# A change to a kernel

A Trainium2 kernel in Tile for eight cores. Each change is traced through the code before it is run; then its result is given, and at the end why.

## The inputs

From the reference program:

~~~python
D_MODEL = 1024
BATCH = 1
SEQ = 512
DEPTH = 1
CONV_DIM = 512
CONV_WIDTH = 3
N_HEADS = 16
N_KV_HEADS = 4
HEAD_DIM = 64
GROUP = N_HEADS // N_KV_HEADS
CMP_LEN = 32
CMP_STRIDE = 16
CMP_HIDDEN = 256
SEL_LEN = 64
SEL_TOP = 16
WINDOW = 512
Q_BLOCK = 64
N_NSA_BRANCHES = 3
D_FF = -(-8 * D_MODEL // (3 * 256)) * 256
EPS = 1e-6
Q_COLS = N_HEADS * HEAD_DIM
KV_COLS = N_KV_HEADS * HEAD_DIM
IN_SIZES = (CONV_DIM, CONV_DIM, CONV_DIM, Q_COLS,
            KV_COLS, KV_COLS, KV_COLS, KV_COLS, KV_COLS, KV_COLS,
            N_NSA_BRANCHES * N_HEADS, D_MODEL, D_MODEL)
IN_COLS = sum(IN_SIZES)
kernel_name = "hybrid_shortconv_nsa_gated_merge"
_drawn_inputs = setup_float32
def setup_float32(seed: int = 0) -> dict:
    key = jax.random.key(0)
    ks = jax.random.split(key, 20)
    L = DEPTH
    nrm = lambda k, shape, fan_in: jax.random.normal(k, shape, jnp.float32) * (fan_in ** -0.5)
    gain = lambda k, shape: 1.0 + 0.05 * jax.random.normal(k, shape, jnp.float32)
    return {
        "x": jax.random.normal(ks[0], (BATCH, SEQ, D_MODEL), jnp.float32),
        "w_in": nrm(ks[1], (L, D_MODEL, IN_COLS), D_MODEL),
        "conv_w": nrm(ks[2], (L, CONV_WIDTH, CONV_DIM), CONV_WIDTH),
        "w_conv_out": nrm(ks[3], (L, CONV_DIM, D_MODEL), CONV_DIM),
        "cmp_pos_k": 0.1 * jax.random.normal(ks[4], (L, CMP_LEN, HEAD_DIM), jnp.float32),
        "cmp_w1_k": nrm(ks[5], (L, CMP_LEN * HEAD_DIM, CMP_HIDDEN), CMP_LEN * HEAD_DIM),
        "cmp_w2_k": nrm(ks[6], (L, CMP_HIDDEN, HEAD_DIM), CMP_HIDDEN),
        "cmp_pos_v": 0.1 * jax.random.normal(ks[7], (L, CMP_LEN, HEAD_DIM), jnp.float32),
        "cmp_w1_v": nrm(ks[8], (L, CMP_LEN * HEAD_DIM, CMP_HIDDEN), CMP_LEN * HEAD_DIM),
        "cmp_w2_v": nrm(ks[9], (L, CMP_HIDDEN, HEAD_DIM), CMP_HIDDEN),
        "w_attn_out": nrm(ks[10], (L, Q_COLS, D_MODEL), Q_COLS),
        "w_o": nrm(ks[11], (L, D_MODEL, D_MODEL), D_MODEL),
        "g_mix": gain(ks[12], (L, D_MODEL)),
        "g_ffn": gain(ks[13], (L, D_MODEL)),
        "w_gate": nrm(ks[14], (L, D_MODEL, D_FF), D_MODEL),
        "w_up": nrm(ks[15], (L, D_MODEL, D_FF), D_MODEL),
        "w_down": nrm(ks[16], (L, D_FF, D_MODEL), D_FF),
        "g_final": gain(ks[17], (D_MODEL,)),
    }
def setup_float32(seed=0):
    import zlib
    import numpy as np
    out = dict(_drawn_inputs(seed))
    spreads = {}
    factors = {'cmp_pos_k': 32.685, 'cmp_pos_v': 3.527}
    for name, (base, spread) in spreads.items():
        noise = np.random.default_rng([zlib.crc32(name.encode()), seed]).standard_normal(out[name].shape)
        drawn = base * np.exp(spread * noise) if base else spread * noise
        out[name] = __import__('jax').numpy.asarray(drawn.astype(out[name].dtype))
    for name, factor in factors.items():
        out[name] = (out[name] * factor).astype(out[name].dtype)
    return out
def setup_inputs():
    return {k: jnp.asarray(v).astype(jnp.bfloat16) for k, v in setup_float32(0).items()}
~~~

## The kernel

This version passes the check below. Parts that the changes do not touch are left out, as marked.

~~~python
from concourse import mybir
import concourse.bass as bass
from concourse.libnrt import PhysicalAddress, get_dma_mask_from_physical, logical_to_physical_core_id
from concourse.masks import make_identity, make_causal_mask
ACT = mybir.ActivationFunctionType
ALU = mybir.AluOpType
AX = mybir.AxisListType
BF = mybir.dt.bfloat16
F32 = mybir.dt.float32
I32 = mybir.dt.int32
ALL8 = ("core_a", "core_b", "hbm")
G8 = [list(range(8))]
EPS = 1e-6
NEG = -1.0e30
def input_shard_spec():
    return {
        "w_gate": (None, None, ALL8),
        "w_up": (None, None, ALL8),
        "w_down": (None, ALL8, None),
    }
def kernel(tc, ins, outs):
    nc = tc.nc
# ... lines 23 to 25 left out
    PE, DVE, SC, GP, SP = nc.tensor, nc.vector, nc.scalar, nc.gpsimd, nc.sync
    pid = nc.partition_id()
    kvh = pid // 2
    with tc.sbuf_pool(name="cst", bufs=1) as C, tc.sbuf_pool(name="wk", bufs=2) as W, \
            tc.sbuf_pool(name="tiny", bufs=4) as T, \
            tc.psum_pool(name="p2", bufs=2) as P, tc.psum_pool(name="p1", bufs=1) as P1:
        def bank(tag, shape=(128, 512), dt=F32):
            return (P if tag in ("pp", "s", "st") else P1).tile(list(shape), dt, name="b_" + tag, tag=tag)
        gm = C.tile([8, 128], BF, name="gm")
        gf = C.tile([8, 128], BF, name="gf")
        pos = C.tile([32, 128], BF, name="pos")
        xtt = C.tile([128, 4, 1024], BF, name="xtt", tag="xt")
        xt = [xtt[:, t, :] for t in range(4)]
        def wload(dst, start, n):
            SP.dma_start(out=dst, in_=win[0, :, bass.ds(start, n)].rearrange("(k p) f -> p k f", p=128))
        wq = C.tile([128, 8, 128], BF, name="wq", tag="x_a")
        wkk = C.tile([128, 8, 128], BF, name="wkk", tag="x_b")
        wvg = C.tile([128, 8, 134], BF, name="wvg")
        wg48 = C.tile([128, 8, 48], BF, name="wg48")
        wcv = C.tile([128, 8, 128], BF, name="wcv", tag="x_c")
        wbhc = C.tile([128, 8, 192], BF, name="wbhc")
        wgc = C.tile([128, 8, 128], BF, name="wgc", tag="x_e")
        wga = C.tile([128, 8, 128], BF, name="wga", tag="x_f")
        w1 = [C.tile([128, 16, 256], BF, name=f"w1{n}", tag=f"w1{n}") for n in "kv"]
        w2 = [C.tile([128, 2, 64], BF, name=f"w2{n}") for n in "kv"]
        for t in range(3):
            SP.dma_start(out=xt[t], in_=x[0, 128 * t:128 * (t + 1), :])
        wload(wkk[:, :, 0:64], 3072 + kvh * 64, 64)
        wload(wkk[:, :, 64:128], 3584 + kvh * 64, 64)
        xn = C.tile([128, 512], BF, name="xn")
        rr0 = C.tile([128, 64], F32, name="rr0")
        R = C.tile([128, 8, 64], F32, name="R")
        cw = C.tile([64, 3], BF, name="cw")
        wco = C.tile([128, 4, 1024], BF, name="wco")
        xo = C.tile([128, 512], BF, name="xo")
        wao = C.tile([128, 8, 1024], BF, name="wao")
        wo = C.tile([128, 8, 1024], BF, name="wo")
        wg = C.tile([128, 8, 352], BF, name="wg")
        wu = C.tile([128, 8, 352], BF, name="wu")
        wd = C.tile([128, 3, 1024], BF, name="wd")
        gfin = C.tile([128, 256], BF, name="gfin")
        idn = C.tile([128, 128], BF, name="idn")
        warm = C.tile([128, 1], F32, name="warm")
        epst = C.tile([128, 1], F32, name="epst")
        onesf = C.tile([128, 128], F32, name="onesf")
        onesb = C.tile([128, 128], BF, name="onesb")
        one1 = C.tile([1, 1], F32, name="one1")
        cm = C.tile([128, 128], BF, name="cm")
        kaug = [C.tile([128, 512], BF, name=f"kaug{b}") for b in range(2)]
        qaug = [C.tile([128, 512], BF, name=f"qaug{h}") for h in range(2)]
        vaug = C.tile([128, 2, 4, 65], BF, name="vaug")
        mc = C.tile([128, 4, 32], F32, name="mc")
        vcb = C.tile([64, 128], BF, name="vcb")
        upad = C.tile([64, 514], BF, name="upad")
        quad = C.tile([128, 4, 32], F32, name="quad")
        pairf = C.tile([128, 64], F32, name="pairf")
        def periodic(ap, period, value):
            GP.memset(ap, 0.0)
            for o in range(0, 128, period):
                GP.affine_select(out=ap, in_=ap, compare_op=ALU.not_equal, fill=value, base=-o,
                                 pattern=[[0, n] for n in ap.shape[1:-1]] + [[-1, period]], channel_multiplier=1)
        gmT = C.tile([128, 8], F32, name="gmT")
        gfT = C.tile([128, 8], F32, name="gfT")
        posT = C.tile([128, 32], BF, name="posT")
        nT = C.tile([128, 8, 512], BF, name="nT", tag="big0")
        oT = C.tile([128, 8, 64], BF, name="oT")
        bcv = C.tile([64, 8, 64], BF, name="bcv")
        Gc = C.tile([128, 8, 64], BF, name="Gc")
        Ga = C.tile([128, 8, 64], BF, name="Ga")
        oA = C.tile([128, 8, 64], BF, name="oA")
        bA = C.tile([64, 8, 64], BF, name="bA")
        GcA = C.tile([128, 8, 64], BF, name="GcA")
        GaA = C.tile([128, 8, 64], BF, name="GaA")
        perm = lambda ap: ap.rearrange("p (t s a) -> p t s a", t=4, s=8)
        own = lambda ap: ap.rearrange("p s (t a) -> p t s a", t=4)
        def behind(tiles, ap):
            for t in tiles:
                DVE.tensor_copy(t, ap)
        with tc.manual_schedule(engines={mybir.EngineType.PE, mybir.EngineType.DVE, mybir.EngineType.Activation, mybir.EngineType.Pool, mybir.EngineType.SP}):
            with tc.collective(replica_groups=G8, shared_outs=[bA[:], GcA[:], oA[:], GaA[:], R[:]], sems=5) as cc:
                DVE.memset(epst[:], EPS)
                SC.activation(warm[:], epst[:], ACT.Sqrt)
                SC.dma_start(out=gm[:], in_=ins["g_mix"][0, :].rearrange("(k p) -> k p", p=128))
                apid = nc.scalar.partition_id()
                for hf in range(2):
                    SC.dma_start(out=xn[64 * hf:64 * hf + 64, :], in_=x[0, bass.ds(apid * 64, 64), 512 * hf:512 * hf + 512])
                SC.dma_start(out=xt[3], in_=x[0, 384:512, :])
                dumb = C.tile([128, 128], BF, name="dumb")
                DVE.memset(dumb[:], 0.0)
                DVE.memset(onesf[:], 1.0 / 1024)
                DVE.memset(onesb[:], 1.0 / 1024)
                DVE.memset(one1[:], 1.0)
                for b in range(2):
                    DVE.memset(qaug[b][64:128, :], 0.0)
# ... lines 120 to 123 left out
                dum = bank("o")
                def spin(n):
                    for _ in range(n):
                        PE.matmul(dum[:, 0:128], lhsT=dumb[:], rhs=dumb[:], start=True, stop=True)
                spin(18)
                pg = bank("m", (128, 64), BF)
                PE.transpose(pg[:, 0:8], gm[:], idn[0:8, 0:8])
                DVE.tensor_copy(gmT[:], pg[:, 0:8])
                spin(4)
                jk2 = C.tile([128, 512], BF, name="jk2")
                ssn = C.tile([128, 1], F32, name="ssn")
                dsn = C.tile([128, 64], F32, name="dsn")
                pss = bank("m", (128, 68))
                for t in range(4):
                    pt = [bank("pp", (128, 5, 128), BF), bank("s", (128, 3, 128), BF)]
                    for k in (0, 5, 1, 6, 2, 7, 3, 4):
                        PE.transpose(pt[k // 5][:, k % 5, :], xt[t][:, 128 * k:128 * k + 128], idn[:])
                    for k in range(5, 8):
                        SC.activation(nT[:, k, 128 * t:128 * t + 128], pt[1][:, k - 5, :], ACT.Copy, scale=gmT[:, k:k + 1])
                    DVE.tensor_tensor(nT[:, 0:5, 128 * t:128 * t + 128], pt[0][:], gmT[:, 0:5].unsqueeze(2).to_broadcast([128, 5, 128]), op=ALU.mult)
                    if t == 1:
                        SC.activation(jk2[:], xn[:], ACT.Square, accum_out=ssn[:])
                    elif t == 2:
                        DVE.tensor_scalar(dsn[:], pairf[:], ssn[:], None, op0=ALU.mult)
                        PE.matmul(pss[:, 0:64], lhsT=onesf[:], rhs=dsn[:], start=True, stop=True)
                        SC.activation(rr0[:], pss[:, 0:64], ACT.Sqrt, bias=epst[:])
                        DVE.reciprocal(rr0[:], rr0[:])
                        inc = cc.remote_dma_broadcast_einops(R[:], rr0[:], remote_sem=cc.sems[4], repeat="R p f -> S p R f")
                        cc.wait_inc(cc.sems[4], inc, acquire=[R[:]])
                        behind((wq[0:1, 0, 0:1],), rr0[0:1, 0:1])
                SC.activation(warm[:], epst[:], ACT.Exp)
                wload(wq[:], 1536 + pid * 128, 128)
                wload(wcv[:, :, 0:64], 2560 + kvh * 64, 64)
                wload(wcv[:, :, 64:128], 2816 + kvh * 64, 64)
                wload(wvg[:, :, 0:64], 3328 + kvh * 64, 64)
                wload(wvg[:, :, 64:128], 3840 + kvh * 64, 64)
                wload(wg48[:], 4096, 48)
                SP.dma_start(out=gf[:], in_=ins["g_ffn"][0, :].rearrange("(k p) -> k p", p=128))
                SP.dma_start(out=pos[0:16, :], in_=ins["cmp_pos_k"][0].rearrange("(j p) d -> j (p d)", p=2))
# ... lines 163 to 181 left out
                def load_wo(hf):
                    SP.dma_start(out=wo[:, 4 * hf:4 * hf + 4, :], in_=ins["w_o"][0, 512 * hf:512 * hf + 512, :].rearrange("(r p) f -> p r f", p=128))
# ... lines 184 to 192 left out
                def proj(w, m):
                    ps = bank("pp")
                    for k in range(8):
                        PE.matmul(ps[0:m, :], lhsT=w[:, k, :], rhs=nT[:, k, :], start=(k == 0), stop=(k == 7))
                    return ps
                def mul(out, a, b):
                    DVE.tensor_tensor(out, a, b, op=ALU.mult)
# ... lines 200 to 207 left out
                for t in range(4):
                    PE.matmul(prv[:, t:t + 1], lhsT=Rn[0:1, 128 * t:128 * t + 128], rhs=one1[:], start=True, stop=True)
                rv = C.tile([128, 4], F32, name="rv")
                rh = C.tile([128, 4], F32, name="rh")
                DVE.tensor_copy(rv[:], prv[:])
                DVE.tensor_scalar(rh[:], prv[:], 0.5, None, op0=ALU.mult)
                DVE.tensor_copy(wvg[:, :, 128:134].rearrange("p k (b h) -> p k b h", h=2),
                                wg48[:].rearrange("p k (b h) -> p k b h", h=16)[:, :, :, bass.ds(2 * pid, 2)])
                periodic(quad[:], 32, 1.0 / 1024)
                msum = C.tile([128, 2, 32], BF, name="msum")
                GP.memset(msum[:], 0.0)
                for t in range(2):
                    for r in range(8):
                        GP.affine_select(out=msum[:, t, 16 * t:16 * t + 16], in_=msum[:, t, 16 * t:16 * t + 16], compare_op=ALU.not_equal, fill=1.0,
                                         base=-16 * r, pattern=[[-1, 16]], channel_multiplier=1)
                R2 = C.tile([64, 512], F32, name="R2")
                GP.tensor_tensor(R2[:], Rn[0:64, :], Rn[0:64, :], op=ALU.mult)
                blk = [C.tile([128, 16, 32], BF, name=f"blk{n}") for n in "kv"]
                gat = C.tile([128, 4, 6], F32, name="gat")
                negm = [C.tile([128, 4, 2], BF, name=f"negm{h}") for h in range(2)]
                osum = C.tile([128, 4, 128], F32, name="osum")
                osb = C.tile([128, 4, 128], BF, name="osb")
                obc = C.tile([128, 4, 2, 64], F32, name="obc")
                kcm = C.tile([64, 32], BF, name="kcm")
                ge = C.tile([128, 4, 32], BF, name="ge")
                z = C.tile([128, 4, 32], F32, name="z")
                pce = C.tile([128, 4, 2, 32], BF, name="pce")
                ic = C.tile([128, 4, 2], F32, name="ic")
                def stage_cv():
                    ps = bank("pp")
                    for k in range(8):
                        PE.matmul(ps[:], lhsT=wcv[:, k, :], rhs=nT[:, k, :], start=(k == 0), stop=(k == 7))
                        yield
                    cvt = C.tile([128, 512], BF, name="cvt")
                    mul(cvt[:], ps[:], Rn)
                    for i in range(2):
                        src = cvt[64 * i:64 * i + 64, :]
                        for p in range(2):
                            for jj in range(2):
                                ap = src[:, 16 * jj:16 * jj + 496].rearrange("d (n j p) -> d j n p", j=8, p=2)[:, :, :, p]
                                (SC.copy if jj and i == 0 else GP.tensor_copy)(blk[i][64 * p:64 * p + 64, 8 * jj:8 * jj + 8, 0:31], ap)
                def stage_v():
                    for t2 in range(2):
                        pv = bank("mo"[t2], (128, 2, 134))
                        for t in range(2):
                            for k in range(8):
                                tt = 2 * t2 + t
                                PE.matmul(pv[:, t, :], lhsT=nT[:, k, 128 * tt:128 * tt + 128], rhs=wvg[:, k, :], start=(k == 0), stop=(k == 7))
                                if k % 4 == 3:
                                    yield
                        for t in range(2):
                            tt = 2 * t2 + t
                            SC.activation(vaug[:, :, tt, 0:64], pv[:, t, 0:128].rearrange("p (b d) -> p b d", b=2), ACT.Copy, scale=rv[:, tt:tt + 1])
                            SC.activation(gat[:, tt, :], pv[:, t, 128:134], ACT.Tanh, scale=rh[:, tt:tt + 1])
                    DVE.tensor_scalar(gat[:], gat[:], 0.5, 0.5, op0=ALU.mult, op1=ALU.add)
                cwf = C.tile([64, 3], F32, name="cwf")
                dcw = C.tile([64, 3, 64], BF, name="dcw")
                bA2 = C.tile([128, 4, 64], BF, name="bA2")
                hs = C.tile([128, 512], BF, name="hs")
                bs = C.tile([64, 512], BF, name="bs")
                u0 = C.tile([64, 512], F32, name="u0")
                def stage_h():
                    ph = bank("pp")
                    for k in range(8):
                        PE.matmul(ph[:], lhsT=wbhc[:, k, 0:128], rhs=nT[:, k, :], start=(k == 0), stop=(k == 7))
                        yield
                    SC.copy(hs[64:128, :], ph[64:128, :])
                    mul(bs[:], ph[0:64, :], Rn[0:64, :])
                    GP.tensor_copy(cwf[:], cw[:])
                    for k in range(3):
                        GP.tensor_scalar(dcw[:, k, :], idn[0:64, 0:64], cwf[:, k:k + 1], None, op0=ALU.mult)
                def stage_conv():
                    pc = bank("pp")
                    for k in range(8):
                        PE.matmul(pc[:], lhsT=wbhc[:, k, 64:192], rhs=nT[:, k, :], start=(k == 0), stop=(k == 7))
                        yield
                    mul(u0[:], pc[64:128, :], hs[64:128, :])
                    GP.tensor_tensor(upad[:, 2:514], u0[:], R2[:], op=ALU.mult)
                def stage_taps():
                    pcv = bank("pp")
                    for k in range(3):
                        PE.matmul(pcv[0:64, :], lhsT=dcw[:, k, :], rhs=upad[:, k:k + 512], start=(k == 0), stop=(k == 2))
                    yield
                    mul(own(bcv[:]), perm(pcv[0:64, :]), perm(bs[:]))
                    swap(0, bA, bcv)
                def stage_yconv():
                    b2 = bA[:].rearrange("p (j o) f -> p j o f", o=2)
                    for o in range(2):
                        DVE.tensor_copy(bA2[64 * o:64 * o + 64], b2[:, :, o])
                    for c in range(8):
                        for r in range(4):
                            PE.matmul(yc[:, c, :], lhsT=wco[:, r, 128 * c:128 * c + 128], rhs=bA2[:, r, :], start=(r == 0), stop=(r == 3))
                        if c % 2:
                            yield
                xoT = C.tile([128, 2, 4, 64], BF, name="xoT")
                def stage_xo():
                    pxo = bank("pp", (128, 4, 2, 64), BF)
                    for c in range(4):
                        PE.transpose(pxo[:, c].rearrange("p h i -> p (h i)"), xo[:, 128 * c:128 * c + 128], idn[:])
                    SC.copy(xoT[:].rearrange("p h c i -> p c h i"), pxo[:])
                    yield
                def stage_gate(w, dst, i, far):
                    ps = bank("pp")
                    for k in range(8):
                        PE.matmul(ps[:], lhsT=w[:, k, :], rhs=nT[:, k, :], start=(k == 0), stop=(k == 7))
                        yield
                    tg = W.tile([128, 512], F32, name="tg")
                    mul(tg[:], ps[:], Rn)
                    yield
                    SC.activation(tg[:], tg[:], ACT.Tanh, scale=0.5)
                    yield
                    DVE.tensor_scalar(own(dst[:]), perm(tg[:]), 0.5, 0.5, op0=ALU.mult, op1=ALU.add)
                    swap(i, far, dst)
                def stage_pos():
                    pg2 = bank("m", (128, 64), BF)
                    PE.transpose(pg2[:, 0:8], gf[:], idn[0:8, 0:8])
                    PE.transpose(pg2[:, 32:64], pos[:], idn[0:32, 0:32])
                    DVE.tensor_copy(gfT[:], pg2[:, 0:8])
                    DVE.tensor_copy(posT[:], pg2[:, 32:64])
                    for i in range(2):
                        GP.tensor_copy(blk[i][:, :, 31:32], posT[:, 16 * i:16 * i + 16].unsqueeze(2))
                    yield
                def stage_hid(i):
                    pc = bank("mo"[i], (128, 2, 32))
                    for hc in range(2):
                        for j in range(16):
                            PE.matmul(pc[:, hc, :], lhsT=w1[i][:, j, 128 * hc:128 * hc + 128], rhs=blk[i][:, j, :], start=(j == 0), stop=(j == 15))
                            if j % 8 == 7:
                                yield
                    pcb = T.tile([128, 2], F32, name="pcb")
                    DVE.tensor_copy(pcb[:], pc[:, :, 31])
                    DVE.tensor_tensor(z[:, 2 * i:2 * i + 2, :], pc[:], pcb[:].unsqueeze(2).to_broadcast([128, 2, 32]), op=ALU.add)
                def stage_gelu():
                    z2 = C.tile([128, 4, 32], F32, name="z2")
                    mul(z2[:], z[:], z[:])
                    DVE.tensor_scalar(z2[:], z2[:], 0.044715, 1.0, op0=ALU.mult, op1=ALU.add)
                    mul(z2[:], z2[:], z[:])
                    yield
                    yield
                    yield
                    th = C.tile([128, 4, 32], F32, name="th")
                    SC.activation(th[:], z2[:], ACT.Tanh, scale=0.7978845608028654)
                    yield
                    DVE.scalar_tensor_tensor(ge[:], in0=th[:], scalar=1.0, in1=z[:], op0=ALU.add, op1=ALU.mult)
                    ge2 = C.tile([128, 2, 2, 32], BF, name="ge2")
                    for d in range(2):
                        GP.tensor_copy(ge2[:, :, d, :], ge[:, 2:4, :])
                    yield
                    yield
                    pk = bank("m", (64, 128))
                    for hc in range(2):
                        PE.matmul(pk[:, 0:32], lhsT=w2[0][:, hc, :], rhs=ge[:, hc, :], start=(hc == 0), stop=(hc == 1))
                    for hc in range(2):
                        PE.matmul(pk[:, 64:128], lhsT=ge2[:, hc, :, :].rearrange("p a b -> p (a b)"), rhs=w2[1][:, hc, :], start=(hc == 0), stop=(hc == 1))
                    SC.activation(kcm[:], pk[:, 0:32], ACT.Copy, scale=0.5)
                    SC.activation(vcb[0:32, 0:64], pk[0:32, 64:128], ACT.Copy, scale=0.5)
                    SC.activation(vcb[32:64, 64:128], pk[32:64, 64:128], ACT.Copy, scale=0.5)
                    yield
                    yield
                def stage_cscore():
                    sc = bank("o", (128, 4, 2, 32))
                    for t in range(4):
                        for h in range(2):
                            PE.matmul(sc[:, t, h, :], lhsT=qaug[h][0:64, 128 * t:128 * t + 128], rhs=kcm[:], start=True, stop=True)
                    yield
                    sm = C.tile([128, 4, 2, 32], F32, name="sm")
                    DVE.tensor_tensor(sm[:], sc[:], mc[:].unsqueeze(2).to_broadcast([128, 4, 2, 32]), op=ALU.add)
                    mx = C.tile([128, 4, 2], F32, name="mxc")
                    DVE.tensor_reduce(mx[:], sm[:], axis=AX.X, op=ALU.max)
                    DVE.tensor_scalar(mx[:], mx[:], -1.0e20, None, op0=ALU.max)
                    DVE.tensor_tensor(sm[:], sm[:], mx[:].unsqueeze(3).to_broadcast([128, 4, 2, 32]), op=ALU.subtract)
                    yield
                    yield
                    yield
                    SC.activation(pce[:], sm[:], ACT.Exp, scale=0.125)
                    yield
                    pct = bank("m", (64, 512), BF)
                    for t in range(4):
                        PE.transpose(pct[:, 128 * t:128 * t + 128], pce[:, t].rearrange("p h n -> p (h n)"), idn[:])
                    dc = C.tile([128, 4, 2], F32, name="dc")
                    DVE.tensor_reduce(dc[:], pce[:], axis=AX.X, op=ALU.add)
                    DVE.tensor_scalar(ic[:], dc[:], 1e-30, None, op0=ALU.max)
                    DVE.reciprocal(ic[:], ic[:])
                    mul(ic[:], ic[:], gat[:, :, 0:2])
                    yield
                    pcs = C.tile([64, 512], BF, name="pcs")
                    SC.copy(pcs[:], pct[:])
                    yield
                    yield
                    oc = bank("o", (128, 4, 2, 64))
                    for t in range(4):
                        PE.matmul(oc[:, t].rearrange("p h d -> p (h d)"), lhsT=pcs[:, 128 * t:128 * t + 128], rhs=vcb[:], start=True, stop=True)
                    yield
                    mul(obc[:], oc[:], ic[:].unsqueeze(3).to_broadcast([128, 4, 2, 64]))
                    yield
                def both(a, b):
                    live = [iter(a), iter(b)]
                    while live:
                        for g in list(live):
                            try:
                                next(g)
                            except StopIteration:
                                live.remove(g)
                                continue
                            yield
                def chain(*gs):
                    for g in gs:
                        yield from g
                def splice(g, n, h):
                    g = iter(g)
                    for _ in range(n):
                        next(g)
                        yield
                    yield from h
                    yield from g
                def row_max(h, nf, hook=None):
                    mt = T.tile([128, 4, 2], F32, name="mt")
                    for t in range(4):
                        n = 128 * (t + 1)
                        nb = 2 if t < 2 else 1
                        for b0 in range(0, 2, nb):
                            s = bank("s", (128, nb, 512 // nb))
                            for bi in range(nb):
                                PE.matmul(s[:, bi, 0:n], lhsT=qaug[h][:, n - 128:n], rhs=kaug[b0 + bi][:, 0:n], start=True, stop=False)
                                PE.matmul(s[:, bi, n - 128:n], lhsT=idn[:], rhs=cm[:], start=False, stop=True)
                            DVE.tensor_reduce(mt[:, t, b0:b0 + nb], s[:, :, 0:n], axis=AX.X, op=ALU.max)
                            fill(nf)
                        if t == 1 and hook:
                            hook()
                    DVE.tensor_scalar(negm[h][:], mt[:], -1.0, None, op0=ALU.mult)
                def put_max(h):
                    nm = bank("s", (66, 512), BF)
                    for t in range(4):
                        PE.transpose(nm[64:66, 128 * t:128 * t + 128], negm[h][:, t, :], idn[:])
                    SC.copy(qaug[h][64:66, :], nm[64:66, :])
                def scores(h, b, fills):
                    pts = []
                    for j in range(4):
                        st = bank("st")
                        n = 512 - 128 * j
                        PE.matmul(st[:, 0:n], lhsT=kaug[b][:, 128 * j:128 * j + 128], rhs=qaug[h][:, 128 * j:512], start=True, stop=True)
                        pt = W.tile([128, 512], BF, name=f"pt{j}")
                        SC.activation(pt[:, 0:n], st[:, 0:n], ACT.Exp, scale=0.125)
                        GP.affine_select(out=pt[:, 0:128], in_=pt[:, 0:128], compare_op=ALU.is_ge, fill=0.0, base=0, pattern=[[1, 128]], channel_multiplier=-1)
                        pts.append(pt)
                        fill(fills[j])
                    return pts
                def weigh(h, b, pts):
                    o = bank("s", (128, 4, 65))
                    for t in range(4):
                        for j in range(t + 1):
                            PE.matmul(o[:, t, :], lhsT=pts[j][:, 128 * (t - j):128 * (t - j) + 128], rhs=vaug[:, b, j, :], start=(j == 0), stop=(j == t))
                    ir = T.tile([128, 4], F32, name="ir")
                    DVE.tensor_scalar(ir[:], o[:, :, 64], 1e-30, None, op0=ALU.max)
                    DVE.reciprocal(ir[:], ir[:])
                    mul(ir[:], ir[:], gat[:, :, 2 * (b + 1) + h])
                    irb = ir[:].unsqueeze(2).to_broadcast([128, 4, 64])
                    hsl = slice(64 * h, 64 * h + 64)
                    if b == 0:
                        mul(osum[:, :, hsl], o[:, :, 0:64], irb)
                    else:
                        ob = W.tile([128, 4, 64], F32, name="ob")
                        mul(ob[:], o[:, :, 0:64], irb)
                        (DVE if h else GP).tensor_tensor((osb if h else osum)[:, :, hsl], osum[:, :, hsl], ob[:], op=ALU.add)
                def swap(i, d, s):
                    inc = cc.remote_dma_broadcast_einops(d[:], s[:], remote_sem=cc.sems[i], rearrange="R p S f -> S p R f")
                    cc.wait_inc(cc.sems[i], inc, acquire=[d[:]])
                work = chain(stage_cv(), stage_v(), stage_pos(),
                             both(chain(stage_h(), stage_conv(), splice(stage_gate(wgc, Gc, 1, GcA), 5, stage_taps()), stage_xo(), stage_gate(wga, Ga, 3, GaA)),
                                  chain(stage_hid(0), stage_hid(1), stage_gelu(), stage_cscore())))
                def fill(n):
                    for _ in range(n):
                        next(work, None)
                fill(8)
                row_max(0, 1)
                row_max(1, 2, lambda: put_max(0))
                p00 = scores(0, 0, (3, 4, 3, 3))
                put_max(1)
                p01 = scores(0, 1, (3, 4, 3, 3))
                weigh(0, 0, p00)
                p10 = scores(1, 0, (3, 4, 3, 3))
                weigh(0, 1, p01)
                p11 = scores(1, 1, (3, 4, 3, 3))
                weigh(1, 0, p10)
                GP.tensor_tensor(osum[:, :, 64:128], osum[:, :, 64:128], obc[:, :, 1, :], op=ALU.add)
                GP.tensor_tensor(osb[:, :, 0:64], osum[:, :, 0:64], obc[:, :, 0, :], op=ALU.add)
                weigh(1, 1, p11)
                yc = bank("pp", (128, 8, 64))
                m1 = C.tile([128, 8, 64], F32, name="m1", tag="x_a")
                fill(100)
                work = stage_yconv()
                fill(2)
                pot = bank("m", (128, 512), BF)
                for t in range(4):
                    PE.transpose(pot[:, 128 * t:128 * t + 128], osb[:, t, :], idn[:])
                DVE.tensor_copy(own(oT[:]), perm(pot[:]))
                swap(2, oA, oT)
                behind((wo[0:1, 4, 0:1], wg[0:1, 0, 0:1]), oT[0:1, 0, 0:1])
                load_wo(1)
                SP.dma_start(out=wg[:], in_=ins["w_gate"][0].rearrange("(k p) f -> p k f", p=128))
                fill(100)
                mul(m1[:], yc[:], GcA[:])
                SC.activation(warm[:], epst[:], ACT.Sqrt)
                dum = bank("o")
                spin(24)
            cols = ((0, 2), (2, 4), (4, 8))
            phT = [bank(tag, (128, b - a, 64)) for tag, (a, b) in zip(("m", "o", "st"), cols)]
            for p, (a, b) in zip(phT, cols):
                PE.matmul(p[:].rearrange("p c i -> p (c i)"), lhsT=idn[:], rhs=xoT[:].rearrange("p h c i -> p (h c) i")[:, a:b, :].rearrange("p c i -> p (c i)"), start=True, stop=False)
            mix = C.tile([128, 8, 64], BF, name="mix")
            m2 = C.tile([128, 8, 64], F32, name="m2", tag="x_b")
            for ch in range(4):
                ya = bank("s", (128, 2, 64))
                cs = slice(2 * ch, 2 * ch + 2)
                for c in range(2):
                    for r in range(8):
                        col = 128 * (2 * ch + c)
                        PE.matmul(ya[:, c, :], lhsT=wao[:, r, col:col + 128], rhs=oA[:, r, :], start=(r == 0), stop=(r == 7))
                mul(m2[:, cs, :], ya[:], GaA[:, cs, :])
                DVE.tensor_tensor(mix[:, cs, :], m1[:, cs, :], m2[:, cs, :], op=ALU.add)
            def out_proj(i, k0, k1):
                a, b = cols[i]
                for c in range(a, b):
                    for k in range(k0, k1):
                        PE.matmul(phT[i][:, c - a, :], lhsT=wo[:, k, 128 * c:128 * c + 128], rhs=mix[:, k, :], start=False, stop=(k == 7 and c == b - 1))
            for i, k0, k1 in ((0, 0, 6), (1, 0, 4), (0, 6, 8), (1, 4, 8), (2, 0, 8)):
                out_proj(i, k0, k1)
            gh = [C.tile([128, b - a, 64], BF, name=f"gh{i}") for i, (a, b) in enumerate(cols)]
            N2 = [C.tile([128, b - a, 8, 64], BF, name=f"N2{i}", tag=("w1k", "w1v", "N2c")[i]) for i, (a, b) in enumerate(cols)]
            rr = C.tile([128, 64], F32, name="rr")
            RR = C.tile([128, 8, 64], F32, name="RR", tag="x_c")
            rtok = C.tile([128, 4], F32, name="rtok")
            hT = [C.tile([128, 8, 64], BF, name=f"hT{i}") for i in range(2)]
            sqT = C.tile([128, 8, 64], BF, name="sqT")
            for i, (a, b) in enumerate(cols):
                mul(gh[i][:], phT[i][:], gfT[:, a:b].unsqueeze(2).to_broadcast([128, b - a, 64]))
                SC.activation(sqT[:, a:b], phT[i][:], ACT.Square)
            for i, (a, b) in enumerate(cols):
                SC.copy(hT[0][:, a:b], phT[i][:])
# ... lines 547 to 553 left out
            act = C.tile([128, 3, 512], BF, name="act")
            Dtt = C.tile([128, 4, 1024], BF, name="Dtt", tag="xt")
            RS = C.tile([128, 4, 1024], BF, name="RS")
            FA = C.tile([128, 4, 1024], BF, name="FA", tag="big0")
            FO = [C.tile([128, 256], BF, name=f"FO{i}") for i in range(3)]
# ... lines 559 to 561 left out
            def gate_up(i, j, g):
                w = wu if g else wg
                a, b = cols[i]
                if i == 0:
                    gps[j, g] = bank(gtag[3 * g + j])
                for k in range(a, b):
                    PE.matmul(gps[j, g][0:ms[j], :], lhsT=w[:, k, 128 * j:128 * j + ms[j]],
                              rhs=N2[i][:, k - a].rearrange("p r i -> p (r i)"), start=(k == 0), stop=(k == 7))
            with tc.collective(replica_groups=G8, shared_outs=[n[:] for n in N2] + [RR[:]], sems=4) as cc:
                for i in range(3):
                    i0 = cc.remote_dma_broadcast_einops(N2[i][:], gh[i][:], remote_sem=cc.sems[i], repeat="R p c f -> S p c R f")
                    cc.wait_inc(cc.sems[i], i0, acquire=[N2[i][:]])
                pss = bank("pp", (128, 64))
                for c in range(8):
                    PE.matmul(pss[:], lhsT=onesb[:], rhs=sqT[:, c, :], start=(c == 0), stop=(c == 7))
                SC.activation(rr[:], pss[:], ACT.Sqrt, bias=epst[:])
                DVE.reciprocal(rr[:], rr[:])
                SC.activation(warm[:], rr[:, 0:1], ACT.Silu)
                i2 = cc.remote_dma_broadcast_einops(RR[:], rr[:], remote_sem=cc.sems[3], repeat="R p f -> S p R f")
                cc.wait_inc(cc.sems[3], i2, acquire=[RR[:]])
                for i in range(2):
                    for j in range(3):
                        gate_up(i, j, 0)
            rrow = C.tile([1, 4, 8, 16], F32, name="rrow")
            GP.tensor_copy(rrow[:].rearrange("o t r a -> o r t a"), RR[0:1].rearrange("o r (t a) -> o r t a", t=4))
            GP.memset(FA[:], 0.0)
            pr = lambda ap: ap.rearrange("p (s t a) -> p s t a", s=8, t=4)
            sgs = []
            for j in range(3):
                m = ms[j]
                gate_up(2, j, 0)
                sg = C.tile([128, 512], F32, name=f"sg{j}")
                mul(sg[0:m, :], gps[j, 0][0:m, :], RR[0:m].rearrange("p r i -> p (r i)"))
                SC.activation(sg[0:m, :], sg[0:m, :], ACT.Silu)
                sgs.append(sg)
            for j in range(3):
                m = ms[j]
                for i in range(3):
                    gate_up(i, j, 1)
                if j == 1:
                    prt = bank("pp", (128, 4))
                    for t in range(4):
                        PE.matmul(prt[:, t:t + 1], lhsT=rrow[:, t].rearrange("o r a -> o (r a)"), rhs=one1[:], start=True, stop=True)
                    DVE.tensor_copy(rtok[:], prt[:])
                mul(act[0:m, j, :].rearrange("p (t s a) -> p s t a", t=4, s=8), pr(sgs[j][0:m, :]), pr(gps[j, 1][0:m, :]))
            SC.activation(warm[:], epst[:], ACT.Sqrt)
            pieces = ((0, 2), (2, 3), (3, 4))
            psf = [None] * 3
            def residual(p):
                psf[p] = bank(("pp", "pp", "s")[p], (128, 256))
                i0 = (0, 32, 32)[p]
                for half in range(2):
# ... lines 614 to 623 left out
            def keep(t):
                dst = Dtt[:, t].rearrange("p (h f) -> p h f", h=2)
                DVE.tensor_scalar(dst[:, 0], pd[t, 0][:], rtok[:, t:t + 1], None, op0=ALU.mult)
                SC.activation(dst[:, 1], pd[t, 1][:], ACT.Copy, scale=rtok[:, t:t + 1])
            orr = out[0].rearrange("(t q) f -> q t f", q=128)
            def total(p):
# ... lines 630 to 633 left out
                ssf = T.tile([128, 1], F32, name="ssf")
                SC.activation(jk2[:, 0:256], psf[p][:], ACT.Square, accum_out=ssf[:])
                return ssf
            def norm(p, ssf):
                psr = bank("st", (128, 1))
                PE.matmul(psr[:], lhsT=quad[:].rearrange("p c i -> p (c i)"), rhs=ssf[:], start=True, stop=True)
                rf = T.tile([128, 1], F32, name="rf")
# ... lines 641 to 644 left out
            with tc.collective(replica_groups=G8, shared_outs=[RS[:], FA[:]], sems=6) as cc:
                def spread(p):
                    a, b = pieces[p]
                    i0 = cc.remote_dma_broadcast_einops(RS[:, a:b], Dtt[:, a:b], remote_sem=cc.sems[p], rearrange="R (S a) t f -> S (R a) t f")
                    cc.wait_inc(cc.sems[p], i0, acquire=[RS[:, a:b]])
                def gather(p):
                    a, b = pieces[p]
                    for arm in tc.SwitchCoreId([mybir.EngineType.Pool]):
# ... lines 653 to 660 left out
                        if me == 0:
                            cc.wait_inc(cc.sems[3 + p], sum(bin(m).count("1") for m in masks), acquire=[FA[:, a:b]])
                residual(0)
                residual(1)
# ... lines 665 to 690 left out
~~~

## The check

Each version is built for the chip and then run in the instruction-level simulator with its race detector on. The run must end, and the outputs must be finite and agree with the reference within bounds. A version can fail by a data race, a semaphore race, a deadlock, NaN or inf, wrong values, a read of memory that it has not written, or a refusal by the build. The simulator fills memory that was never written with NaN and refuses most reads of bytes that still belong to an earlier tile. Tile gives a tile its slot at its first write; tiles of one tag take their slots in the order in which the code first writes them, while other ready work may be reordered; a deadlock over slots is found when the kernel is built.

## Change 1, to the kernel above

~~~diff
--- before.py
+++ after.py
@@ -50,8 +50,6 @@
         w2 = [C.tile([128, 2, 64], BF, name=f"w2{n}") for n in "kv"]
         for t in range(3):
             SP.dma_start(out=xt[t], in_=x[0, 128 * t:128 * (t + 1), :])
-        wload(wkk[:, :, 0:64], 3072 + kvh * 64, 64)
-        wload(wkk[:, :, 64:128], 3584 + kvh * 64, 64)
         xn = C.tile([128, 512], BF, name="xn")
         rr0 = C.tile([128, 64], F32, name="rr0")
         R = C.tile([128, 8, 64], F32, name="R")
@@ -106,10 +104,13 @@
                 DVE.memset(epst[:], EPS)
                 SC.activation(warm[:], epst[:], ACT.Sqrt)
                 SC.dma_start(out=gm[:], in_=ins["g_mix"][0, :].rearrange("(k p) -> k p", p=128))
+                SC.dma_start(out=xt[3], in_=x[0, 384:512, :])
                 apid = nc.scalar.partition_id()
                 for hf in range(2):
                     SC.dma_start(out=xn[64 * hf:64 * hf + 64, :], in_=x[0, bass.ds(apid * 64, 64), 512 * hf:512 * hf + 512])
-                SC.dma_start(out=xt[3], in_=x[0, 384:512, :])
+                wload(wkk[:, :, 0:64], 3072 + kvh * 64, 64)
+                wload(wkk[:, :, 64:128], 3584 + kvh * 64, 64)
+                wload(wq[:], 1536 + pid * 128, 128)
                 dumb = C.tile([128, 128], BF, name="dumb")
                 DVE.memset(dumb[:], 0.0)
                 DVE.memset(onesf[:], 1.0 / 1024)
@@ -129,7 +130,6 @@
                 pg = bank("m", (128, 64), BF)
                 PE.transpose(pg[:, 0:8], gm[:], idn[0:8, 0:8])
                 DVE.tensor_copy(gmT[:], pg[:, 0:8])
-                spin(4)
                 jk2 = C.tile([128, 512], BF, name="jk2")
                 ssn = C.tile([128, 1], F32, name="ssn")
                 dsn = C.tile([128, 64], F32, name="dsn")
@@ -138,21 +138,22 @@
                     pt = [bank("pp", (128, 5, 128), BF), bank("s", (128, 3, 128), BF)]
                     for k in (0, 5, 1, 6, 2, 7, 3, 4):
                         PE.transpose(pt[k // 5][:, k % 5, :], xt[t][:, 128 * k:128 * k + 128], idn[:])
+                    if t == 2:
+                        SC.activation(jk2[:], xn[:], ACT.Square, accum_out=ssn[:])
+                        GP.tensor_scalar(dsn[:], pairf[:], ssn[:], None, op0=ALU.mult)
                     for k in range(5, 8):
                         SC.activation(nT[:, k, 128 * t:128 * t + 128], pt[1][:, k - 5, :], ACT.Copy, scale=gmT[:, k:k + 1])
                     DVE.tensor_tensor(nT[:, 0:5, 128 * t:128 * t + 128], pt[0][:], gmT[:, 0:5].unsqueeze(2).to_broadcast([128, 5, 128]), op=ALU.mult)
-                    if t == 1:
-                        SC.activation(jk2[:], xn[:], ACT.Square, accum_out=ssn[:])
-                    elif t == 2:
-                        DVE.tensor_scalar(dsn[:], pairf[:], ssn[:], None, op0=ALU.mult)
+                    if t:
+                        spin((0, 4, 8, 8)[t])
+                    if t == 3:
                         PE.matmul(pss[:, 0:64], lhsT=onesf[:], rhs=dsn[:], start=True, stop=True)
                         SC.activation(rr0[:], pss[:, 0:64], ACT.Sqrt, bias=epst[:])
                         DVE.reciprocal(rr0[:], rr0[:])
                         inc = cc.remote_dma_broadcast_einops(R[:], rr0[:], remote_sem=cc.sems[4], repeat="R p f -> S p R f")
                         cc.wait_inc(cc.sems[4], inc, acquire=[R[:]])
-                        behind((wq[0:1, 0, 0:1],), rr0[0:1, 0:1])
+                        behind((wcv[0:1, 0, 0:1],), rr0[0:1, 0:1])
                 SC.activation(warm[:], epst[:], ACT.Exp)
-                wload(wq[:], 1536 + pid * 128, 128)
                 wload(wcv[:, :, 0:64], 2560 + kvh * 64, 64)
                 wload(wcv[:, :, 64:128], 2816 + kvh * 64, 64)
                 wload(wvg[:, :, 0:64], 3328 + kvh * 64, 64)
@@ -214,6 +215,9 @@
                 DVE.tensor_copy(wvg[:, :, 128:134].rearrange("p k (b h) -> p k b h", h=2),
                                 wg48[:].rearrange("p k (b h) -> p k b h", h=16)[:, :, :, bass.ds(2 * pid, 2)])
                 periodic(quad[:], 32, 1.0 / 1024)
+                same = C.tile([16, 4, 16], F32, name="same")
+                GP.memset(same[:], 0.0)
+                GP.affine_select(out=same[:], in_=same[:], compare_op=ALU.not_equal, fill=1.0, base=0, pattern=[[0, 4], [-1, 16]], channel_multiplier=1)
                 msum = C.tile([128, 2, 32], BF, name="msum")
                 GP.memset(msum[:], 0.0)
                 for t in range(2):
@@ -291,9 +295,6 @@
                     mul(own(bcv[:]), perm(pcv[0:64, :]), perm(bs[:]))
                     swap(0, bA, bcv)
                 def stage_yconv():
-                    b2 = bA[:].rearrange("p (j o) f -> p j o f", o=2)
-                    for o in range(2):
-                        DVE.tensor_copy(bA2[64 * o:64 * o + 64], b2[:, :, o])
                     for c in range(8):
                         for r in range(4):
                             PE.matmul(yc[:, c, :], lhsT=wco[:, r, 128 * c:128 * c + 128], rhs=bA2[:, r, :], start=(r == 0), stop=(r == 3))
@@ -342,9 +343,8 @@
                     mul(z2[:], z[:], z[:])
                     DVE.tensor_scalar(z2[:], z2[:], 0.044715, 1.0, op0=ALU.mult, op1=ALU.add)
                     mul(z2[:], z2[:], z[:])
-                    yield
-                    yield
-                    yield
+                    for _ in range(5):
+                        yield
                     th = C.tile([128, 4, 32], F32, name="th")
                     SC.activation(th[:], z2[:], ACT.Tanh, scale=0.7978845608028654)
                     yield
@@ -352,8 +352,8 @@
                     ge2 = C.tile([128, 2, 2, 32], BF, name="ge2")
                     for d in range(2):
                         GP.tensor_copy(ge2[:, :, d, :], ge[:, 2:4, :])
-                    yield
-                    yield
+                    for _ in range(4):
+                        yield
                     pk = bank("m", (64, 128))
                     for hc in range(2):
                         PE.matmul(pk[:, 0:32], lhsT=w2[0][:, hc, :], rhs=ge[:, hc, :], start=(hc == 0), stop=(hc == 1))
@@ -380,6 +380,7 @@
                     yield
                     yield
                     SC.activation(pce[:], sm[:], ACT.Exp, scale=0.125)
+                    yield
                     yield
                     pct = bank("m", (64, 512), BF)
                     for t in range(4):
@@ -440,7 +441,7 @@
                     for t in range(4):
                         PE.transpose(nm[64:66, 128 * t:128 * t + 128], negm[h][:, t, :], idn[:])
                     SC.copy(qaug[h][64:66, :], nm[64:66, :])
-                def scores(h, b, fills):
+                def scores(h, b, fills, hook=None):
                     pts = []
                     for j in range(4):
                         st = bank("st")
@@ -451,6 +452,8 @@
                         GP.affine_select(out=pt[:, 0:128], in_=pt[:, 0:128], compare_op=ALU.is_ge, fill=0.0, base=0, pattern=[[1, 128]], channel_multiplier=-1)
                         pts.append(pt)
                         fill(fills[j])
+                        if j == 1 and hook:
+                            hook()
                     return pts
                 def weigh(h, b, pts):
                     o = bank("s", (128, 4, 65))
@@ -472,40 +475,46 @@
                 def swap(i, d, s):
                     inc = cc.remote_dma_broadcast_einops(d[:], s[:], remote_sem=cc.sems[i], rearrange="R p S f -> S p R f")
                     cc.wait_inc(cc.sems[i], inc, acquire=[d[:]])
+                ga = stage_gate(wga, Ga, 3, GaA)
                 work = chain(stage_cv(), stage_v(), stage_pos(),
-                             both(chain(stage_h(), stage_conv(), splice(stage_gate(wgc, Gc, 1, GcA), 5, stage_taps()), stage_xo(), stage_gate(wga, Ga, 3, GaA)),
-                                  chain(stage_hid(0), stage_hid(1), stage_gelu(), stage_cscore())))
+                             both(chain(stage_h(), stage_conv(), splice(stage_gate(wgc, Gc, 1, GcA), 5, stage_taps()), stage_xo()),
+                                  chain(stage_hid(0), stage_hid(1), stage_gelu(), stage_cscore())),
+                             (next(ga) for _ in range(8)))
                 def fill(n):
                     for _ in range(n):
                         next(work, None)
+                def partial():
+                    weigh(1, 0, p10)
                 fill(8)
                 row_max(0, 1)
                 row_max(1, 2, lambda: put_max(0))
                 p00 = scores(0, 0, (3, 4, 3, 3))
                 put_max(1)
-                p01 = scores(0, 1, (3, 4, 3, 3))
-                weigh(0, 0, p00)
-                p10 = scores(1, 0, (3, 4, 3, 3))
-                weigh(0, 1, p01)
-                p11 = scores(1, 1, (3, 4, 3, 3))
-                weigh(1, 0, p10)
+                p01 = scores(0, 1, (3, 4, 3, 3), lambda: weigh(0, 0, p00))
+                p10 = scores(1, 0, (3, 4, 3, 3), lambda: weigh(0, 1, p01))
+                p11 = scores(1, 1, (3, 4, 3, 3), partial)
+                fill(100)
                 GP.tensor_tensor(osum[:, :, 64:128], osum[:, :, 64:128], obc[:, :, 1, :], op=ALU.add)
                 GP.tensor_tensor(osb[:, :, 0:64], osum[:, :, 0:64], obc[:, :, 0, :], op=ALU.add)
+                bA_pairs = bA[:].rearrange("p (j o) f -> p j o f", o=2)
+                for o in range(2):
+                    DVE.tensor_copy(bA2[64 * o:64 * o + 64], bA_pairs[:, :, o])
                 weigh(1, 1, p11)
                 yc = bank("pp", (128, 8, 64))
                 m1 = C.tile([128, 8, 64], F32, name="m1", tag="x_a")
+                work = stage_yconv()
                 fill(100)
-                work = stage_yconv()
-                fill(2)
+                next(ga)
                 pot = bank("m", (128, 512), BF)
                 for t in range(4):
                     PE.transpose(pot[:, 128 * t:128 * t + 128], osb[:, t, :], idn[:])
                 DVE.tensor_copy(own(oT[:]), perm(pot[:]))
                 swap(2, oA, oT)
+                for _ in ga:
+                    pass
                 behind((wo[0:1, 4, 0:1], wg[0:1, 0, 0:1]), oT[0:1, 0, 0:1])
                 load_wo(1)
                 SP.dma_start(out=wg[:], in_=ins["w_gate"][0].rearrange("(k p) f -> p k f", p=128))
-                fill(100)
                 mul(m1[:], yc[:], GcA[:])
                 SC.activation(warm[:], epst[:], ACT.Sqrt)
                 dum = bank("o")
@@ -530,13 +539,15 @@
                 for c in range(a, b):
                     for k in range(k0, k1):
                         PE.matmul(phT[i][:, c - a, :], lhsT=wo[:, k, 128 * c:128 * c + 128], rhs=mix[:, k, :], start=False, stop=(k == 7 and c == b - 1))
-            for i, k0, k1 in ((0, 0, 6), (1, 0, 4), (0, 6, 8), (1, 4, 8), (2, 0, 8)):
+            for i, k0, k1 in ((0, 0, 4), (1, 0, 4), (2, 0, 2), (0, 4, 8), (1, 4, 8), (2, 2, 8)):
                 out_proj(i, k0, k1)
             gh = [C.tile([128, b - a, 64], BF, name=f"gh{i}") for i, (a, b) in enumerate(cols)]
             N2 = [C.tile([128, b - a, 8, 64], BF, name=f"N2{i}", tag=("w1k", "w1v", "N2c")[i]) for i, (a, b) in enumerate(cols)]
             rr = C.tile([128, 64], F32, name="rr")
             RR = C.tile([128, 8, 64], F32, name="RR", tag="x_c")
             rtok = C.tile([128, 4], F32, name="rtok")
+            r16 = C.tile([16, 4], F32, name="r16")
+            rsel = C.tile([16, 4, 16], F32, name="rsel")
             hT = [C.tile([128, 8, 64], BF, name=f"hT{i}") for i in range(2)]
             sqT = C.tile([128, 8, 64], BF, name="sqT")
             for i, (a, b) in enumerate(cols):
@@ -567,7 +578,7 @@
                 for k in range(a, b):
                     PE.matmul(gps[j, g][0:ms[j], :], lhsT=w[:, k, 128 * j:128 * j + ms[j]],
                               rhs=N2[i][:, k - a].rearrange("p r i -> p (r i)"), start=(k == 0), stop=(k == 7))
-            with tc.collective(replica_groups=G8, shared_outs=[n[:] for n in N2] + [RR[:]], sems=4) as cc:
+            with tc.collective(replica_groups=G8, shared_outs=[n[:] for n in N2] + [RR[:], rtok[:]], sems=5) as cc:
                 for i in range(3):
                     i0 = cc.remote_dma_broadcast_einops(N2[i][:], gh[i][:], remote_sem=cc.sems[i], repeat="R p c f -> S p c R f")
                     cc.wait_inc(cc.sems[i], i0, acquire=[N2[i][:]])
@@ -577,13 +588,15 @@
                 SC.activation(rr[:], pss[:], ACT.Sqrt, bias=epst[:])
                 DVE.reciprocal(rr[:], rr[:])
                 SC.activation(warm[:], rr[:, 0:1], ACT.Silu)
+                DVE.tensor_tensor(rsel[:], rr[0:16].rearrange("p (t a) -> p t a", t=4), same[:], op=ALU.mult)
+                DVE.tensor_reduce(r16[:], rsel[:], axis=AX.X, op=ALU.add)
                 i2 = cc.remote_dma_broadcast_einops(RR[:], rr[:], remote_sem=cc.sems[3], repeat="R p f -> S p R f")
                 cc.wait_inc(cc.sems[3], i2, acquire=[RR[:]])
+                i3 = cc.remote_dma_broadcast_einops(rtok[:], r16[:], remote_sem=cc.sems[4], repeat="R a t -> S (R a) t")
+                cc.wait_inc(cc.sems[4], i3, acquire=[rtok[:]])
                 for i in range(2):
                     for j in range(3):
                         gate_up(i, j, 0)
-            rrow = C.tile([1, 4, 8, 16], F32, name="rrow")
-            GP.tensor_copy(rrow[:].rearrange("o t r a -> o r t a"), RR[0:1].rearrange("o r (t a) -> o r t a", t=4))
             GP.memset(FA[:], 0.0)
             pr = lambda ap: ap.rearrange("p (s t a) -> p s t a", s=8, t=4)
             sgs = []
@@ -598,11 +611,6 @@
                 m = ms[j]
                 for i in range(3):
                     gate_up(i, j, 1)
-                if j == 1:
-                    prt = bank("pp", (128, 4))
-                    for t in range(4):
-                        PE.matmul(prt[:, t:t + 1], lhsT=rrow[:, t].rearrange("o r a -> o (r a)"), rhs=one1[:], start=True, stop=True)
-                    DVE.tensor_copy(rtok[:], prt[:])
                 mul(act[0:m, j, :].rearrange("p (t s a) -> p s t a", t=4, s=8), pr(sgs[j][0:m, :]), pr(gps[j, 1][0:m, :]))
             SC.activation(warm[:], epst[:], ACT.Sqrt)
             pieces = ((0, 2), (2, 3), (3, 4))
~~~

### Trace

1. Hunks in order.
 - The two `wkk` loads leave the head of the program.
 - They return on SP inside the collective, followed by the `wq` load; `xt[3]` moves ahead of `xn` on the ACT queue.
 - `spin(4)` goes; spins of 4, 8, 8 run at t = 1, 2, 3 into `dum` (tag "o").
 - The `Square` into `ssn` moves to t = 2, `dsn` moves from DVE to Pool, and the `pss`/`rr0`/`R` exchange moves to t = 3. `behind` now marks `wcv`.
 - New `same` [16,4,16] F32, built on Pool.
 - The `bA2` copies leave `stage_yconv` for the main line.
 - Extra yields in `stage_gelu` and `stage_cscore`.
 - `scores` gets a hook at j == 1, so `weigh` runs inside the next `scores`.
 - `ga` is driven by hand: eight steps in `work`, one `next`, then the rest; swap 3 now follows swap 2.
 - `out_proj` order changes.
 - New `r16`, `rsel`; `rtok` becomes a shared output with `cc.sems[4]`, sems=5; `rrow` and `prt` (tag "pp") go.

2. Does removing `behind` on `wq` lose a needed write or wait? `wload(wq[:], ...)` writes all of [128,8,128]. `wq` is the first tile of `x_a`, so nothing older holds the slot; the later holder is `m1`, written at `mul(m1[:], yc[:], GcA[:])`. For `wcv`, DVE writes one element from `rr0`, then two loads cover columns 0:64 and 64:128, so the marker is overwritten in tracked order. `behind` precedes `wload(wcv...)` in program order, and `rr0` does not depend on `wcv`. SP therefore waits on DVE and no loop forms.

3. The t loop by hand. At t = 0 no spin runs. At t = 1 `spin(4)` follows the transposes. At t = 2 ACT does `Square` from `xn`, and Pool runs `dsn = pairf * ssn`. Is that operand set legal on Pool? All are SBUF F32 and the scalar is a [128,1] pointer; PSUM, which the Trainium skill forbids to GpSimd, is not involved. `pairf` was already read at this place by DVE in the passing code, so its (left out) writer is earlier in the program, and the dependency on the new reader is tracked. At t = 3 PE runs 8 transposes, `spin(8)`, then `pss` from `dsn`, written a trip earlier. Between `dum = bank("o")` and the last spin the printed loop opens only "pp" and "s"; `pg` and `pss` are "m". `dum` thus keeps its slot, and only PE touches that bank. The spins use start=True and nothing reads them.

4. Fill counts decide which producers are emitted before the earlier `weigh`. `fill(8)` gives 8. `row_max(0,1)` makes 1+1+2+2 = 6 calls, reaching 14; `row_max(1,2)` adds 12, reaching 26. `stage_cv` has 8 yields and `stage_v` 8, so the final `gat` scaling is emitted on the 17th step. `scores(0,0)` reaches 39; the hook in `p01` fires at 46. `vaug` and `gat` are written well before `weigh(0,0)`.

5. Do the pt slots suffice? W has 2 slots per `pt{j}`. `p00` and `p01` fill both; `weigh(0,0)` runs after j = 1 of `p01`; `p10` starts later and takes `p00`'s slots. `weigh(0,1)` sits inside `p10`, before `p11` takes `p01`'s. `weigh(1,0)` runs inside `p11` and `weigh(1,1)` after it. The names exist: `p10` is assigned before `partial` is called. Tags "s" and "st" have two banks each, and the fill stages use only "pp", "m" and "o". No cycle appears: each `weigh` on PE waits for affine selects of an earlier `scores`, already queued on Pool.

6. Is `work` exhausted before `bA2` and `obc` are read? Branch one of `both`: 8 + 8 + (10 + 1) + 1 = 28 yields. Branch two: hidden 8, gelu 5+1+4+2 = 12, cscore 1+3+2+1+2+1+1 = 11, so 31. The sum is 8+8+1+59+8 = 84. Four scores of 13 bring 26 to 78, and `fill(100)` finishes the rest before the `osum` adds and before the `bA2` copies. `swap(0, bA, bcv)` is therefore emitted with its acquire before DVE reads `bA`. The two copies at o = 0, 1 cover all 128 partitions of `bA2`, as they did inside the stage.

7. `osum` order: `weigh(0,0)` writes 0:64, `weigh(0,1)` adds there, `weigh(1,0)` writes 64:128, Pool adds `obc`, and `weigh(1,1)` writes `osb[:, :, 64:128]`. Both halves of `osb` are whole before the `pot` transposes.

8. Stepping `ga`: eight nexts run k = 0..7, each stopping at the yield after its matmul, so no StopIteration escapes the generator expression. `next(ga)` does `mul(tg, ps, Rn)`; the closing loop does tanh, the sigmoid scaling and swap 3. Does "pp" hold? Order is gate-c `ps`, `pcv`, `pxo`, gate-a `ps`, `yc`. Gate-a `ps` takes the slot freed by gate-c's `mul(tg[:], ps[:], Rn)`. `yc` takes the one freed by `SC.copy(xoT...)`. Gate-a `ps` stays unread across the `yc` matmuls, in another bank, so neither waits for the other.

9. Queue loop? PE: `weigh(1,1)`, `yc`, `pot`. DVE: `bA2`, `weigh(1,1)` arithmetic, `tg`, `oT`. `yc` waits on `bA2`, which waits for a transfer each core issued earlier. `oT` waits for `pot`, whose inputs DVE has already produced. Swap 2 then swap 3 is the same order on every core with separate semaphores. `GaA` is acquired before `m2` reads it.

10. `out_proj`: for i = 0 and 1, k 0..3 then 4..7; for i = 2, k 0..1 then 2..7. Every k occurs once, the start is still the `idn` matmul, and `stop` falls on the last matmul of each group.

11. Does `rtok` keep its value? Formerly `rtok[16r+a, t] = RR[0, r, 16t+a]`. `same[p,t,a]` is 1 where p - a = 0, so `r16[a,t] = rr[a, 16t+a]`. `rr` comes from an all-equal `onesb` lhsT and so is the same on every partition. "R a t -> S (R a) t" puts rank R's rows at 16R+a: 8 × 16 = 128 partitions, all written. Values match. `sems[4]` is new within sems=5 and has one broadcast and one wait; `acquire=[rtok[:]]` precedes `keep`. `RR` is sent by every core before anyone waits for it.

12. Other operands: `rsel` and `r16` are F32 on DVE, partitions 0:16, innermost reduction. SBUF falls: `rrow` took 2048 bytes per partition, and the three new tiles hold 256 + 16 + 256 before padding. Losing `prt` removes one "pp" claim; `one1` still serves `prv`. The memset of `FA` still waits for `nT`'s release and precedes the third collective.

13. Left out, partly left out: the lines before `prv`, `gtag`, and the tail. The changed names needed there (`rtok`, `Rn`, `pairf`) keep their meaning.

14. Weighing: no printed line yields a fault. The riskiest new access is the remote write of `rtok` at rank-dependent partitions, closed by `cc.wait_inc(cc.sems[4], i3, acquire=[rtok[:]])`; next is the long-lived gate-a bank, closed by the two "pp" slots. The forecast is that the version passes.

Verdict before the run: it passes the check (chance of passing: 83 in 100).

### Result

The version passed the check.

## Why change 1 passed

A near version read memory that it had not written, or went out of bounds:

~~~text
concourse.bass_interp.WorkerFailure: Worker process crashed during simulation: 1 (exit code 1), 2 (exit code 1), 3 (exit code 1), 4 (exit code 1), 5 (exit code 1), 6 (exit code 1), 7 (exit code 1), 8 (exit code 1)
Worker 1 raised RuntimeError: Attempt to read data for sbuf tensor obc_479 (id: 79) accessed memory that's uninitialized
(The other workers' errors are in this exception's `raised`, and on stderr.)
~~~

From that version to this one:

~~~diff
--- before.py
+++ after.py
@@ -486,6 +486,4 @@
                 def partial():
                     weigh(1, 0, p10)
-                    GP.tensor_tensor(osum[:, :, 64:128], osum[:, :, 64:128], obc[:, :, 1, :], op=ALU.add)
-                    GP.tensor_tensor(osb[:, :, 0:64], osum[:, :, 0:64], obc[:, :, 0, :], op=ALU.add)
                 fill(8)
                 row_max(0, 1)
@@ -497,4 +495,6 @@
                 p11 = scores(1, 1, (3, 4, 3, 3), partial)
                 fill(100)
+                GP.tensor_tensor(osum[:, :, 64:128], osum[:, :, 64:128], obc[:, :, 1, :], op=ALU.add)
+                GP.tensor_tensor(osb[:, :, 0:64], osum[:, :, 0:64], obc[:, :, 0, :], op=ALU.add)
                 bA_pairs = bA[:].rearrange("p (j o) f -> p j o f", o=2)
                 for o in range(2):
~~~

`obc` is the place that could most easily have broken: the last stage in `work`'s second chain writes it, and only `fill` calls emit that stage. Counting `next` calls: `stage_cv` 8, `stage_v` 8 and `stage_pos` 1 make 17. `both` gives 28 + 31 = 59, and `mul(obc[:], ...)` precedes its last yield, so it is emitted on call 76.

The calls made are 8 + 6 + 12 + 3 × 13 = 65 before `p11`. The hook `partial` fires after 3 + 4 more, at 72. The near version put both Pool adds of `obc` inside `partial`, four calls before `obc` has any write. Its run stopped with "sbuf tensor obc_479 ... accessed memory that's uninitialized", which names the tensor.

In this version `partial` holds only `weigh(1, 0, p10)`. The adds stand after `scores(1, 1, ...)`, which brings the count to 78, and after `fill(100)`, which drains the last six of the 84 steps. The write then comes first in program order, and Tile orders the adds behind it.

The deciding rule is from the code: a generator's write exists only once `next` has reached it, and a dependency runs from an earlier write to a later read. The message confirms the refusal.

The trace in hindsight. Step 6 decides it: its counts (28, 31, 84 and 78) recount correctly, and it places `fill(100)` before the `osum` adds. It does not give the call that writes `obc` (76) or the hook's (72), and step 14 ranks `rtok` as the riskiest access instead.

Step 9 is false in "whose inputs DVE has already produced": `pot` transposes `osb`, whose columns 0:64 come from Pool, `GP.tensor_tensor(osb[:, :, 0:64], ...)`; only 64:128 come from DVE. Its conclusion stands, since that Pool add waits on nothing from `oT`.

Steps 3 and 13 lean on left-out lines for `pairf` and `Rn`. The pass settles the doubts on the `rtok` exchange and slot order in the simulator; the chip was not run.

To carry over. When a consumer moves into a hook between `fill` calls, count the `next` calls made by then against the call that emits its producer. Here 72 against 76 fails, and draining the generator first is safe.
